# Rescheduling the side transposes and output transposes in paged decode attention, with a separate handshake for the output copies

A Trainium2 kernel in raw Bass, reviewed for correctness before it was run.

## The reference

~~~python
import jax, jax.numpy as jnp
from jax import lax
import numpy as np
D_MODEL = 1024
BATCH = 1
SEQ = 1024
DEPTH = 1
DEC_BATCH = 8
DEC_SEQ = 8
PAST_LEN = 4096
PAGE_SIZE = 128
MLA_HEADS = 8
NOPE_DIM = 64
ROPE_DIM = 32
V_DIM = 64
Q_LORA = 384
KV_LORA = 256
MLA_WIDTH = MLA_HEADS * V_DIM
MLA_SCALE = (NOPE_DIM + ROPE_DIM) ** -0.5
ROPE_THETA = 10000.0
Q_BLOCK = 128
CONV_DIM = D_MODEL // 2
CONV_WIDTH = 3
MEM_LEN = 256
X_HEADS = 4
X_HEAD_DIM = 128
X_WIDTH = X_HEADS * X_HEAD_DIM
X_SCALE = X_HEAD_DIM ** -0.5
N_BRANCH = 3
NORM_EPS = 1e-6
DEEPNORM_ALPHA = (2 * DEPTH) ** 0.25
DEEPNORM_BETA = (8 * DEPTH) ** -0.25
NEG_INF = -1e30
SPLIT_SIZES = (Q_LORA, KV_LORA, ROPE_DIM, MLA_WIDTH,
               CONV_DIM, CONV_DIM, CONV_DIM, CONV_DIM,
               X_WIDTH, X_WIDTH, N_BRANCH * D_MODEL)
IN_COLS = int(sum(SPLIT_SIZES))
SPLIT_POINTS = tuple(int(v) for v in np.cumsum(SPLIT_SIZES)[:-1])
kernel_name = "hybrid_mla_shortconv_memxattn_step"
def _rms_norm(x, g):
    xf = x.astype(jnp.float32)
    y = xf * lax.rsqrt(jnp.mean(xf * xf, axis=-1, keepdims=True) + NORM_EPS)
    return (y * g.astype(jnp.float32)).astype(x.dtype)
def _layer_norm(x, g, b):
    xf = x.astype(jnp.float32)
    mu = jnp.mean(xf, axis=-1, keepdims=True)
    var = jnp.mean(jnp.square(xf - mu), axis=-1, keepdims=True)
    y = (xf - mu) * lax.rsqrt(var + NORM_EPS)
    return (y * g.astype(jnp.float32) + b.astype(jnp.float32)).astype(x.dtype)
def _rope(x, pos):
    half = ROPE_DIM // 2
    inv_freq = ROPE_THETA ** (-jnp.arange(half, dtype=jnp.float32) * (2.0 / ROPE_DIM))
    ang = pos.astype(jnp.float32)[:, None] * inv_freq[None, :]
    shape = (ang.shape[0],) + (1,) * (x.ndim - 3) + (half,)
    cos = jnp.cos(ang).reshape(shape)
    sin = jnp.sin(ang).reshape(shape)
    xf = x.astype(jnp.float32)
    x1, x2 = xf[..., :half], xf[..., half:]
    return jnp.concatenate([x1 * cos - x2 * sin, x1 * sin + x2 * cos], axis=-1).astype(x.dtype)
def _project(h, pos, w_in, q_norm_g, kv_norm_g, w_uq, w_uk):
    b, s, _ = h.shape
    (c_q, c_kv, k_r, z_mla, conv_b, conv_c, conv_h, z_conv,
     q_x, z_x, gates) = jnp.split(h @ w_in, SPLIT_POINTS, axis=-1)
    q = (_rms_norm(c_q, q_norm_g) @ w_uq).reshape(b, s, MLA_HEADS, NOPE_DIM + ROPE_DIM)
    q_lat = jnp.einsum("bshn,chn->bshc", q[..., :NOPE_DIM], w_uk)
    q_rope = _rope(q[..., NOPE_DIM:], pos)
    c_kv = _rms_norm(c_kv, kv_norm_g)
    k_r = _rope(k_r, pos)
    pre = conv_c * conv_h
    q_x = q_x.reshape(b, s, X_HEADS, X_HEAD_DIM)
    return q_lat, q_rope, c_kv, k_r, z_mla, conv_b, pre, z_conv, q_x, z_x, gates
def _latent_attention(q_lat, q_rope, ckv, kr, q_pos, k_pos):
    scores = (jnp.einsum("bqhc,btc->bhqt", q_lat, ckv)
              + jnp.einsum("bqhr,btr->bhqt", q_rope, kr)).astype(jnp.float32) * MLA_SCALE
    mask = k_pos[None, :] <= q_pos[:, None]
    scores = jnp.where(mask, scores, NEG_INF)
    p = jax.nn.softmax(scores, axis=-1).astype(ckv.dtype)
    return jnp.einsum("bhqt,btc->bqhc", p, ckv)
def _mla_prompt(q_lat, q_rope, c_kv, k_r, w_uv):
    b, s = q_lat.shape[:2]
    nb = s // Q_BLOCK
    pos = jnp.arange(s, dtype=jnp.int32)
    def to_blocks(t):
        return jnp.moveaxis(t.reshape((b, nb, Q_BLOCK) + t.shape[2:]), 1, 0)
    def one_block(args):
        ql, qr, qp = args
        return _latent_attention(ql, qr, c_kv, k_r, qp, pos)
    o = lax.map(one_block, (to_blocks(q_lat), to_blocks(q_rope), pos.reshape(nb, Q_BLOCK)))
    o = jnp.moveaxis(o, 0, 1).reshape(b, s, MLA_HEADS, KV_LORA)
    return jnp.einsum("bshc,chv->bshv", o, w_uv).reshape(b, s, MLA_WIDTH)
def _mla_sample(q_lat, q_rope, c_kv_new, k_r_new, cache_ckv, cache_kr, layer, page_table, w_uv):
    b, s = q_lat.shape[:2]
    past = page_table.shape[1] * PAGE_SIZE
    k_pos = jnp.arange(past + s, dtype=jnp.int32)
    q_pos = past + jnp.arange(s, dtype=jnp.int32)
    def one_seq(args):
        pt, ql, qr, cn, kn = args
        ckv = jnp.concatenate([cache_ckv[layer, pt].reshape(past, KV_LORA), cn], axis=0)
        kr = jnp.concatenate([cache_kr[layer, pt].reshape(past, ROPE_DIM), kn], axis=0)
        return _latent_attention(ql[None], qr[None], ckv[None], kr[None], q_pos, k_pos)[0]
    o = lax.map(one_seq, (page_table, q_lat, q_rope, c_kv_new, k_r_new))
    return jnp.einsum("bshc,chv->bshv", o, w_uv).reshape(b, s, MLA_WIDTH)
def _short_conv(pre, prev, conv_w):
    s = pre.shape[1]
    full = jnp.concatenate([prev, pre], axis=1)
    out = sum(conv_w[k] * full[:, k:k + s] for k in range(CONV_WIDTH))
    return out, full[:, -(CONV_WIDTH - 1):]
def _mem_kv(mem, w_mk, w_mv):
    b, m, _ = mem.shape
    return ((mem @ w_mk).reshape(b, m, X_HEADS, X_HEAD_DIM),
            (mem @ w_mv).reshape(b, m, X_HEADS, X_HEAD_DIM))
def _cross_attention(q_x, mem_k, mem_v):
    b, s = q_x.shape[:2]
    scores = jnp.einsum("bshd,bmhd->bhsm", q_x, mem_k).astype(jnp.float32) * X_SCALE
    p = jax.nn.softmax(scores, axis=-1).astype(mem_v.dtype)
    return jnp.einsum("bhsm,bmhd->bshd", p, mem_v).reshape(b, s, X_WIDTH)
def _merge(h, y_mla, z_mla, y_conv, z_conv, y_x, z_x, gates,
           w_p_mla, w_p_conv, w_p_x, w_o, ln_g, ln_b):
    b, s, d = h.shape
    g = jax.nn.sigmoid(gates.astype(jnp.float32)).astype(h.dtype).reshape(b, s, N_BRANCH, d)
    m = (g[:, :, 0] * ((y_mla * jax.nn.silu(z_mla)) @ w_p_mla)
         + g[:, :, 1] * ((y_conv * jax.nn.silu(z_conv)) @ w_p_conv)
         + g[:, :, 2] * ((y_x * jax.nn.silu(z_x)) @ w_p_x))
    return _layer_norm(DEEPNORM_ALPHA * h + m @ w_o, ln_g, ln_b)
def setup_inputs(seed: int = 0) -> dict:
    key = jax.random.key(seed)
    ks = iter(jax.random.split(key, 32))
    def nrm(shape, scale=1.0):
        return jax.random.normal(next(ks), shape, jnp.float32) * scale
    n_pages = PAST_LEN // PAGE_SIZE
    n_used = DEC_BATCH * n_pages
    n_pool = n_used + n_used // 4
    page_table = jax.random.permutation(next(ks), n_pool)[:n_used].reshape(DEC_BATCH, n_pages).astype(jnp.int32)
    L = DEPTH
    return {
        "x_prompt": nrm((BATCH, SEQ, D_MODEL)),
        "x_sample": nrm((DEC_BATCH, DEC_SEQ, D_MODEL)),
        "mem_prompt": nrm((BATCH, MEM_LEN, D_MODEL)),
        "cache_ckv": nrm((L, n_pool, PAGE_SIZE, KV_LORA)),
        "cache_kr": nrm((L, n_pool, PAGE_SIZE, ROPE_DIM)),
        "cache_conv": nrm((L, DEC_BATCH, CONV_WIDTH - 1, CONV_DIM)),
        "cache_mem_k": nrm((L, DEC_BATCH, MEM_LEN, X_HEADS, X_HEAD_DIM)),
        "cache_mem_v": nrm((L, DEC_BATCH, MEM_LEN, X_HEADS, X_HEAD_DIM)),
        "page_table": page_table,
        "w_in": nrm((L, D_MODEL, IN_COLS), D_MODEL ** -0.5),
        "q_norm_g": 1.0 + nrm((L, Q_LORA), 0.01),
        "kv_norm_g": 1.0 + nrm((L, KV_LORA), 0.01),
        "w_uq": nrm((L, Q_LORA, MLA_HEADS * (NOPE_DIM + ROPE_DIM)), Q_LORA ** -0.5),
        "w_uk": nrm((L, KV_LORA, MLA_HEADS, NOPE_DIM), KV_LORA ** -0.5),
        "w_uv": nrm((L, KV_LORA, MLA_HEADS, V_DIM), KV_LORA ** -0.5),
        "conv_w": nrm((L, CONV_WIDTH, CONV_DIM), CONV_WIDTH ** -0.5),
        "w_mk": nrm((L, D_MODEL, X_WIDTH), D_MODEL ** -0.5),
        "w_mv": nrm((L, D_MODEL, X_WIDTH), D_MODEL ** -0.5),
        "w_p_mla": nrm((L, MLA_WIDTH, D_MODEL), MLA_WIDTH ** -0.5),
        "w_p_conv": nrm((L, CONV_DIM, D_MODEL), CONV_DIM ** -0.5),
        "w_p_x": nrm((L, X_WIDTH, D_MODEL), X_WIDTH ** -0.5),
        "w_o": nrm((L, D_MODEL, D_MODEL), DEEPNORM_BETA * D_MODEL ** -0.5),
        "ln_g": 1.0 + nrm((L, D_MODEL), 0.01),
        "ln_b": nrm((L, D_MODEL), 0.01),
    }
def reference(x_prompt, x_sample, mem_prompt, cache_ckv, cache_kr, cache_conv, cache_mem_k,
              cache_mem_v, page_table, w_in, q_norm_g, kv_norm_g, w_uq, w_uk, w_uv, conv_w,
              w_mk, w_mv, w_p_mla, w_p_conv, w_p_x, w_o, ln_g, ln_b):
    pos_p = jnp.arange(x_prompt.shape[1], dtype=jnp.float32)
    pos_s = PAST_LEN + jnp.arange(x_sample.shape[1], dtype=jnp.float32)
    hp, hs = x_prompt, x_sample
    ckv_p, kr_p, conv_p, memk_p, memv_p, ckv_s, kr_s, conv_s = [], [], [], [], [], [], [], []
    for l in range(DEPTH):
        (q_lat, q_rope, c_kv, k_r, z_mla, conv_b, pre, z_conv,
         q_x, z_x, gates) = _project(hp, pos_p, w_in[l], q_norm_g[l], kv_norm_g[l], w_uq[l], w_uk[l])
        y_mla = _mla_prompt(q_lat, q_rope, c_kv, k_r, w_uv[l])
        zero_prev = jnp.zeros((hp.shape[0], CONV_WIDTH - 1, CONV_DIM), pre.dtype)
        conv_out, conv_state = _short_conv(pre, zero_prev, conv_w[l])
        mem_k, mem_v = _mem_kv(mem_prompt, w_mk[l], w_mv[l])
        y_x = _cross_attention(q_x, mem_k, mem_v)
        hp = _merge(hp, y_mla, z_mla, conv_b * conv_out, z_conv, y_x, z_x, gates,
                    w_p_mla[l], w_p_conv[l], w_p_x[l], w_o[l], ln_g[l], ln_b[l])
        ckv_p.append(c_kv); kr_p.append(k_r); conv_p.append(conv_state)
        memk_p.append(mem_k); memv_p.append(mem_v)
        (q_lat, q_rope, c_kv, k_r, z_mla, conv_b, pre, z_conv,
         q_x, z_x, gates) = _project(hs, pos_s, w_in[l], q_norm_g[l], kv_norm_g[l], w_uq[l], w_uk[l])
        y_mla = _mla_sample(q_lat, q_rope, c_kv, k_r, cache_ckv, cache_kr, l, page_table, w_uv[l])
        conv_out, conv_state = _short_conv(pre, cache_conv[l], conv_w[l])
        y_x = _cross_attention(q_x, cache_mem_k[l], cache_mem_v[l])
        hs = _merge(hs, y_mla, z_mla, conv_b * conv_out, z_conv, y_x, z_x, gates,
                    w_p_mla[l], w_p_conv[l], w_p_x[l], w_o[l], ln_g[l], ln_b[l])
        ckv_s.append(c_kv); kr_s.append(k_r); conv_s.append(conv_state)
    return (hp, hs,
            jnp.stack(ckv_p), jnp.stack(kr_p), jnp.stack(conv_p),
            jnp.stack(memk_p), jnp.stack(memv_p),
            jnp.stack(ckv_s), jnp.stack(kr_s), jnp.stack(conv_s))
_drawn_inputs = setup_inputs
def setup_inputs(seed=0):
    import zlib
    import numpy as np
    out = dict(_drawn_inputs(seed))
    spreads = {}
    factors = {'cache_ckv': 8.0,
     'cache_kr': 8.0,
     'cache_mem_k': 4.407,
     'cache_mem_v': 3.513,
     'q_norm_g': 8.0,
     'kv_norm_g': 5.642,
     'w_uq': 3.374,
     'w_uk': 3.754,
     'w_p_x': 3.294,
     'ln_g': 5.643,
     'ln_b': 5.817}
    for name, (base, spread) in spreads.items():
        noise = np.random.default_rng([zlib.crc32(name.encode()), seed]).standard_normal(out[name].shape)
        drawn = base * np.exp(spread * noise) if base else spread * noise
        out[name] = __import__('jax').numpy.asarray(drawn.astype(out[name].dtype))
    for name, factor in factors.items():
        out[name] = (out[name] * factor).astype(out[name].dtype)
    return out
~~~

## The kernel before

This version passed the check below.

Parts that the change does not touch are left out, as marked.

~~~python
from contextlib import ExitStack
import numpy as np
import concourse.bass as bass
from concourse import mybir
F32 = mybir.dt.float32
F32R = mybir.dt.float32r
I32 = mybir.dt.int32
ALU = mybir.AluOpType
ACT = mybir.ActivationFunctionType
AX = mybir.AxisListType.X
P = 128
BANK = 512
TOP = 229344
D = 1024
KT = D // P
SEQ, DECB, DECS, MEM = 1024, 8, 8, 256
CONV_W = 3
NS = DECB * DECS
T = SEQ + NS
NPT = SEQ // P
NT = NPT + 1
PAST, PAGE = 4096, 128
NPAGES = PAST // PAGE
H, NOPE, ROPE, VD = 8, 64, 32, 64
QK = NOPE + ROPE
HALF = ROPE // 2
QL, KVL = 384, 256
QT, CT = QL // P, KVL // P
MLAW, CONVD, XH, XD = H * VD, D // 2, 4, 128
XW = XH * XD
LAT = QL + KVL + ROPE
MLA_SCALE = float(QK) ** -0.5
X_SCALE = float(XD) ** -0.5
EPS = 1e-6
ALPHA = 2.0 ** 0.25
NEG = -1e30
C_ZM = LAT
C_B = C_ZM + MLAW
C_C = C_B + CONVD
C_H = C_C + CONVD
C_ZC = C_H + CONVD
C_QX = C_ZC + CONVD
C_ZX = C_QX + XW
C_G = C_ZX + XW
KV_EARLY, KV_MID, DEC_SPACE = 2, 3, 61088
PIECES = [(0, 384), (384, 352), (736, 352)]
NP = len(PIECES)
PW = T // 4
KH = KT // 2
B11, T1, T3, T4, T2, B21, B22 = range(7)
GW = PW // 2
# ... lines 52 to 65 left out
def project_latents(nc, ps, a, k, at):
    m = Map(nc, k["low"])
    xs, junk = m("p1_xs", [P, 2, D]), m("p1_junk", [P, QL])
    W = LAT + XW
    m = Map(nc, k["high"])
    RAW, CUT = 7, 256
    wr = m("p1_wr", [P, RAW, LAT])
    NW = 2 * KT
# ... lines 74 to 100 left out
    SETS = 8
# ... lines 102 to 105 left out
    NGR = 4 * KH
# ... lines 107 to 111 left out
    with ExitStack() as c:
# ... lines 113 to 129 left out
        def _(sp):
            sp.dma_start(k["ident"][:, :], a["ident"]).then_inc(consts, 16)
            def w_dma(u):
                if u >= RAW:
# ... lines 134 to 402 left out
HEAD_PARTS = (2, 0, 3, 1)
# ... lines 404 to 420 left out
def make_qkv(nc, ps, a, k, at, block):
# ... lines 422 to 437 left out
    LAST = NPT
    with ExitStack() as c:
# ... lines 440 to 536 left out
        def _(act):
# ... lines 538 to 569 left out
            def head_high(n):
                act.wait_ge(h_turned, n + 1)
                src, high, _ = head_ends(n)
                for to in high:
                    last = nc.scalar.activation(to, src, ACT.Copy)
                last.then_inc(h_high, 1)
            hi(0)
# ... lines 577 to 593 left out
        def _(dve):
# ... lines 595 to 620 left out
            def head_low(n):
                dve.wait_ge(h_high, n + 1)
                src, high, low = head_ends(n)
                for to, of in zip(low, high):
                    last = dve.tensor_tensor(to, src, f32(of), ALU.subtract)
                last.then_inc(h_low, 1)
            def key_low(u):
# ... lines 628 to 642 left out
BLOCKS = [3, 0, 2, 1]
def prompt_attention(nc, ps, a, k, at, block):
# ... lines 645 to 649 left out
    PR, PT, LAG = 8, 4, 3
    QB = 2 * P
# ... lines 652 to 657 left out
    NB = len(blocks)
    units = [(h, 2 * j + e) for h, j in blocks for e in range(2)]
    NU = len(units)
    n_chunks = lambda n: units[n][1] // 4 + 1
    def turns(g):
        h = g // 4 + 1
        return [("turn", h, part) for part in ((1,), (2, 3), (0,), ())[g % 4]] if g < NB and h < H else []
    PAIRS = [[((0, 0), (0, 1)), ((0, 2), (0, 3))], [((1, 0), (2, 0))], [((2, 1), (2, 2))], [((3, 0), (3, 1))]]
    def pairs(g):
        if not 0 <= g < NB:
            return []
        return [[("chunk", g - g % 4 + b, m) for b, m in pair] for pair in PAIRS[g % 4]]
# ... lines 670 to 672 left out
    ring = []
    for g in range(NB + LAG):
        ring += chunks(g - LAG)[:2] + by_pe(g) + chunks(g - LAG)[2:]
    place = {r: p for p, r in enumerate(ring)}
    chunk_no = {r: c for c, r in enumerate([r for r in ring if r[0] == "chunk"])}
    turn_no = {r: c for c, r in enumerate([r for g in range(NB) for r in turns(g)])}
    block_end = [place[("chunk", g, j)] + 1 for g, (_, j) in enumerate(blocks)]
    def members(item):
# ... lines 681 to 684 left out
    with ExitStack() as c:
# ... lines 686 to 716 left out
        def _(pe):
            def turn(item):
# ... lines 719 to 722 left out
                for j in range(4):
                    i = (part % 2) * 4 + j
                    src = k["q"][:, i, n * QK:(n + 1) * QK]
                    last = pe.transpose(ps[0:QK, 4 + p % 2, j * P:(j + 1) * P], src, k["ident"][:, :])
                last.then_inc(turned, 1)
            def turn_probs(item):
                _, g, m = item
                p = place[item]
# ... lines 731 to 733 left out
                for x, (kt, e) in enumerate(members(item)):
                    last = pe.transpose(ps[:, 4 + p % 2, x * P:(x + 1) * P],
                                        pr[:, (2 * g + e) % PR, kt * P:(kt + 1) * P], k["ident"][:, :])
                last.then_inc(turned, 1)
            def scores(n):
                h, i = units[n]
                s, b = h % 2, 2 * (n % 2)
                if h and n % NPT == 0:
                    pe.wait_ge(lo_done, 4 * h - 1)
                elif h and n % NPT == 2:
                    pe.wait_ge(lo_done, 4 * h)
                if n >= 2:
                    pe.wait_ge(exped, n - 1)
                elif n == 0:
                    pe.wait_ge(k["h_low"], len(HEAD_PARTS))
                    pe.wait_ge(k["first_low"], 2)
# ... lines 750 to 772 left out
            behind = []
            for g in range(NB + LAG):
                if g < NB:
                    scores(2 * g)
                if not pairs(g - LAG):
                    scores(2 * g + 1)
                    for item in by_pe(g):
                        turn(item)
# ... lines 781 to 785 left out
                for x, pair in enumerate(pairs(g - LAG)):
                    for item in pair:
                        turn_probs(item)
                    if x == 0 and g < NB:
                        scores(2 * g + 1)
                    if x == 0:
                        for item in by_pe(g):
# ... lines 793 to 799 left out
        def _(act):
# ... lines 801 to 825 left out
            def keep_low(g):
# ... lines 827 to 830 left out
                nc.scalar.activation(low[:, g % 2, q0:QB], ps[VD:2 * VD, 6 + g % 2, q0:QB], ACT.Copy).then_inc(low_done, 1)
            for g in range(NB + LAG + 1):
                mine = [item for item in chunks(g - LAG) if chunk_no[item] % 2 == 0]
                if 1 <= g <= NB:
                    exp(2 * g - 1)
                if g == 1:
                    keep_keys(nc, ps, k, 6)
                    keep_keys(nc, ps, k, 7)
                for item in mine[:1]:
                    keep(item)
                if g < NB:
                    exp(2 * g)
                for item in turns(g):
# ... lines 844 to 849 left out
        def _(dve):
# ... lines 851 to 875 left out
            def join(g):
# ... lines 877 to 884 left out
                dve.tensor_tensor(out[:, q0:QB], ps[0:VD, 6 + g % 2, q0:QB], low[:, g % 2, q0:QB],
                                  ALU.add).then_inc(y_done, 1)
            for g in range(NB + LAG + 1):
                mine = [item for item in chunks(g - LAG) if chunk_no[item] % 2 == 1]
                if 1 <= g <= NB:
                    recip(2 * g - 2)
                if g < NB:
                    row_max(2 * g)
                for item in mine[:1]:
                    keep(item)
                if 1 <= g <= NB:
                    recip(2 * g - 1)
                if g < NB:
                    row_max(2 * g + 1)
                for item in turns(g):
# ... lines 900 to 911 left out
G = NPAGES // 4
NG = DECB * G
S, LAG, AHEAD, NSC, IN_FLIGHT = 4, G, 6, G + 4, 4
ROWK, NH, NAT, RAWR = 8, NG // 2, 10, 4
RPP = PAGE // ROWK
# ... lines 917 to 937 left out
KEYS_EARLY = (7, 11, 15, 19, 23, 27, 32, 32)
# ... lines 939 to 968 left out
def cross_prompt(nc, ps, a, k, at, e, clear_old):
    m = Map(nc, at)
    MT = MEM // P
# ... lines 972 to 976 left out
    PR = 4
# ... lines 978 to 985 left out
    KV_BANK, LAT_BANK, KT_BANK = ((7, 4), (5, 6)), (1, 2), (0, 3)
    units = [(4 * b + i, h) for b in range(NPT // 4) for h in range(XH) for i in range(4)]
    NU = len(units)
    k["y_x_rest"] = (*units[NU - 4], 5 + (NU // 4 - 1) % 2)
    with ExitStack() as c:
# ... lines 991 to 1025 left out
        def _(pe):
            for t in range(KT):
                for j in range(MT):
                    last = pe.transpose(ps[:, t // 2, (t % 2) * MEM + j * P:(t % 2) * MEM + (j + 1) * P],
                                        mem[:, j, t * P:(t + 1) * P], k["ident"][:, :])
                if t % 2:
                    last.then_inc(turned, 1)
# ... lines 1033 to 1045 left out
            for h in range(H):
                last = pe.transpose(ps[0:QK, 0, h * NS:(h + 1) * NS], k["q_s"][:, h * QK:(h + 1) * QK],
                                    k["ident"][0:NS, 0:NS])
            last.then_inc(q_turned, 1)
            for t in range(CT):
                for j in range(H // 2):
                    last = pe.transpose(ps[:, 5 + t, j * P:(j + 1) * P], wuk[:, t, j * P:(j + 1) * P], k["ident"][:, :])
            last.then_inc(uk_turned, 1)
            memory(0, wk_low, range(4, KT))
# ... lines 1055 to 1065 left out
            for h in range(XH):
                for j in range(MT):
                    last = pe.transpose(ps[:, KT_BANK[h // 2], (h % 2) * MEM + j * P:(h % 2) * MEM + (j + 1) * P],
                                        mkv[:, 0, j, h * P:(h + 1) * P], k["ident"][:, :])
            last.then_inc(k_turned, 1)
            memory(1, wv_low, range(6, KT))
            pe.wait_ge(lat_kept, 1)
            pe.wait_ge(kt_done, 1)
            def scores(n):
                i, h = units[n]
                if n >= 3:
                    pe.wait_ge(exped, n - 2)
                pe.matmul(ps[:, n % 3, 0:MEM], k["qx"][:, h, i * P:(i + 1) * P], kT[:, h, :],
                          start=True, stop=True).then_inc(scored, 1)
            def turn_probs(n):
                pair = n // 2
                pe.wait_ge(normed, n + 1)
                if n % 2 == 0 and pair >= 2:
                    pe.wait_ge(pt_done, pair - 1)
                for j in range(MT):
                    last = pe.transpose(ps[:, 3 + pair % 2, j * 2 * P + n % 2 * P:j * 2 * P + (n % 2 + 1) * P],
                                        pr[:, n % PR, j * P:(j + 1) * P], k["ident"][:, :])
                last.then_inc(p_turned, 1)
            def values(f):
# ... lines 1090 to 1099 left out
            for n in range(NU + 5):
                if n < NU:
                    scores(n)
                if 3 <= n < NU + 3:
                    turn_probs(n - 3)
                if n >= 8 and n % 4 == 0:
                    values(n // 4 - 2)
# ... lines 1107 to 1226 left out
X_AT = {(T4, 1): 0, (T4, 0): 1, (B22, 1): 2, (B22, 0): 3, (T2, 1): 4, (B21, 0): 5, (B21, 1): 6, (T3, 0): 7,
        (B11, 0): 8, (B11, 1): 9, (T1, 0): 10, (T1, 1): 11, (T2, 0): 12, (T3, 1): 13}
X_EARLY = [(T2, 1), (B21, 0), (B11, 0), (B11, 1), (T1, 1)]
X_PARTS = ((B11, T1, T2), (B21, T3), (B22, T4))
T_ORDER = (T1, T2, T3, T4)
X_BLOCK = 4 * KH * 2 * PW
# ... lines 1233 to 1273 left out
def decode_attention(nc, ps, a, k, at, e, late, clear_old):
    R = H * DECS
    HK = BANK // 2
    NB = KVL // 32
    raw_c, raw_r, raw_in, raw_r_in = e["raw_c"], e["raw_r"], e["raw_in"], e["raw_r_in"]
    qlat, qrope, mask, wuv = e["qlat"], e["qrope"], e["mask"], k["ukv"][:, 1]
    q_rows, q_in = e["q_rows"], e["q_in"]
    kT, rT = e["kT"], e["rT"]
    m = Map(nc, at + 8 * S * P * (NB + 1))
    sc, zero = m("p5_sc", [P, NSC, HK]), m("p5_zero", [P, HK])
    sn = m("p5_sn", [R, 2, NS])
    pt = m("p5_pt", [P, 2, 2, 2, P])
    ptn = m("p5_ptn", [NS, 2, R])
    gmax, nmax, mh = m("p5_gmax", [P, 2, G + 2]), m("p5_nmax", [P, 2]), m("p5_mh", [P, 2])
    tots, tot, rec = m("p5_tots", [P, 2, G + 1]), m("p5_tot", [P, 2]), m("p5_rec", [P, 2])
    tlow, tsum = m("p5_tlow", [R, 2]), m("p5_tsum", [R, 2])
    on, pair_id = m("p5_on", [P, KVL]), m("p5_pair_id", [P, R])
    oT = m("p5_oT", [P, CT, H, NS])
    SIDE = 4
    def bank_at(n):
        return 4 if n // S == 1 else 0
    def probs_at(p):
        return 5 + p // 2 % 2, pt[:, p // 2 % 2]
    def acc(b):
        return 0 if b == DECB - 1 else 7
    assert m.at <= k["kv_at"]
    with ExitStack() as c:
        sem = lambda n: k["sem"]("p5_" + n)
        keys_done, scored, s_done = e["keys_done"], sem("scored"), sem("s_done")
        side_turned, side_kept, cleared = sem("side_turned"), sem("side_kept"), sem("cleared")
        upper, shifted, low_max, maxed, exped = (sem("upper"), sem("shifted"), sem("low_max"), sem("maxed"),
                                                 sem("exped"))
        tot_done, tot_shift, tot_sum, rec_low, recd = (sem("tot_done"), sem("tot_shift"), sem("tot_sum"),
                                                       sem("rec_low"), sem("recd"))
        p_turned, pt_done, pv_done = sem("p_turned"), sem("pt_done"), sem("pv_done")
        o_normed, o_turned, o_placed = sem("o_normed"), sem("o_turned"), sem("o_placed")
        rest_kept = sem("rest_kept")
        y_done, q6_clear = sem("y_done"), sem("q6_clear")
        block = c.enter_context(nc.Block())
        item = lambda b, g: b * (G + 1) + g
        @block.sync
        def _(sp):
            for b in range(2, DECB):
                sp.wait_ge(scored, (b - 1) * G // S)
                load_queries(sp, k, e, b)
                if b >= DECB - KV_EARLY:
                    x = b - (DECB - KV_EARLY)
                    sp.wait_ge(keys_done, NH - 9 + 3 * x)
                    load_mem(sp, a, late["kv"][:, x], x, k["kv_early"][x])
            mid = list(range(KV_EARLY, KV_EARLY + KV_MID))
            for blk, part in X_EARLY:
                if mid and late["x_free"](blk, part) >= NG - LAG:
                    sp.wait_ge(scored, NG // S)
                    for b in mid:
                        load_mem(sp, a, late["kv_mid"][:, b - KV_EARLY], b, k["kv_early"][b])
                    mid = []
                sp.wait_ge(pv_done, late["x_free"](blk, part))
                load_x(sp, k, late, blk, part)
        @block.tensor
        def _(pe):
            def turn_side(j):
                if j:
                    pe.wait_ge(side_kept, j)
                pe.wait_ge(exped, j * (G + 1) + 1)
                last = pe.transpose(ps[0:NS, SIDE, 0:R], sn[:, j % 2, :], k["ident"][0:R, 0:R])
                if 0 < j < DECB - 1:
                    last = turn_out(j - 1)
                last.then_inc(side_turned, 1)
            def turn_out(b):
                pe.wait_ge(o_normed, b + 1)
                for t in range(CT):
                    last = pe.matmul(ps[:, SIDE, (1 + t) * R:(2 + t) * R], on[:, t * P:(t + 1) * P], pair_id[:, :],
                                     start=True, stop=True)
                return last
            def scores(n, part):
                b, new = n // G, n % G == G - S
                x = key_slot(n)
                cols = lambda i, f: ps[f * R:(f + 1) * R, bank_at(n) + i, 0:S * 64].rearrange("p (x w a) -> p x a w", x=S, a=2)
                if 0 in part:
                    pe.wait_ge(q_in[b % 2], 64 * (b // 2 + 1))
                    if n == S:
                        pe.wait_ge(rest_kept, 1)
                    else:
                        pe.wait_ge(s_done, S if n == 2 * S else item(b, n % G))
                    pe.wait_ge(keys_done, n // 2 + 2)
                for d in part:
                    for f in range(2):
                        for i in range(4):
                            rows = slice(32 * i, 32 * (i + 1))
                            last = pe.matmul(cols(i, f), q_rows[rows, b % 2, d, :],
                                             kT[rows, x:x + S, 2 * f:2 * f + 2, d, :], start=(d == 0), stop=False,
                                             tile_position=(32 * i, f * R))
                if NB - 1 not in part:
                    return
                for f in range(2):
                    for i in range(4):
                        rows = slice(32 * i, 32 * (i + 1))
                        last = pe.matmul(cols(i, f), qrope[rows, b, :], rT[rows, x:x + S, 2 * f:2 * f + 2, :],
                                         start=False, stop=not (new and i == 0 and f == 0),
                                         tile_position=(32 * i, f * R))
                if new:
                    o = ps[0:R, bank_at(n), S * 64:S * 64 + NS]
                    for t in range(CT):
                        pe.matmul(o, qlat[:, t, b, :], k["cnT"][:, t, :], start=False, stop=False)
                    last = pe.matmul(o, qrope[0:ROPE, b, :], k["krT"][:, :], start=False, stop=True)
                last.then_inc(scored, 1)
            def turn_probs(p):
                pe.wait_ge(exped, p // G * (G + 1) + 3 + p % G)
                if p >= 4:
                    pe.wait_ge(pt_done, p // 2 - 1)
                for w in range(4):
                    last = pe.transpose(ps[:, probs_at(p)[0], w * P:(w + 1) * P],
                                        sc[:, (p + w // 2) % NSC, w % 2:HK:2],
                                        k["ident"][:, :])
                last.then_inc(p_turned, 1)
            def values(n):
                b, g = n // G, n % G
                pe.wait_ge(pt_done, n // 2 + 1)
                to, held = acc(b), probs_at(n - n % 2)[1]
                if g == 0:
                    pe.wait_ge(side_kept, b + 1)
                    if 0 < b < DECB - 1:
                        pe.wait_ge(o_normed, b)
                    pe.matmul(ps[0:R, to, 0:KVL], ptn[:, b % 2, :], k["cn"][:, :], start=True, stop=False)
                for f in range(2):
                    for e in range(2):
                        last = pe.matmul(ps[e * R:(e + 1) * R, to, 0:KVL], held[:, n % 2, f, e * R:(e + 1) * R],
                                         raw_c[:, raw_slot(n // 2), 4 * (n % 2) + 2 * e + f, :], start=(g == 0 and f == 0 and e == 1),
                                         stop=(g == G - 1 and f == 1))
                last.then_inc(pv_done, 1)
            def pair(p):
                values(p)
                values(p + 1)
            pe.wait_ge(cleared, 1)
            for n in range(0, NG, S):
                p = n - LAG
                if p == 0:
                    scores(n, range(NB))
                    turn_side(0)
                    turn_probs(0)
                elif p > 0 and p % G == 0:
                    scores(n, range(NB // 2))
                    turn_side(p // G)
                    turn_probs(p)
                    scores(n, range(NB // 2, NB))
                else:
                    scores(n, range(NB))
                if p >= 0:
                    turn_probs(p + 2)
                    pair(p)
                    if p % G == 0:
                        turn_probs(p + 4)
                    pair(p + 2)
            turn_side(DECB - 1)
            turn_probs(NG - G)
            for p in range(NG - G, NG, 2):
                if p + 2 < NG:
                    turn_probs(p + 2)
                pair(p)
                if p == NG - G:
                    pe.wait_ge(side_kept, DECB)
                    turn_out(DECB - 2).then_inc(o_turned, 1)
            pe.wait_ge(o_placed, 1)
            turn_out(DECB - 1).then_inc(o_turned, 1)
            pe.wait_ge(o_placed, 2)
            for h in range(H):
                for t in range(CT):
                    last = pe.matmul(ps[0:VD, 7, h * NS:(h + 1) * NS], wuv[:, t, h * VD:(h + 1) * VD], oT[:, t, h, :],
                                     start=(t == 0), stop=(t == CT - 1))
            last.then_inc(y_done, 1)
        def out_cols(b):
            src = ps[:, SIDE, R:(1 + CT) * R].rearrange("p (t h w) -> p t h w", h=H, w=DECS)
            return [(oT[:, t, :, b * DECS:(b + 1) * DECS], src[:, t]) for t in range(CT)]
        @block.scalar
        def _(act):
            def side(j):
                act.wait_ge(side_turned, j + 1)
                last = nc.scalar.activation(ptn[:, j % 2, :], ps[0:NS, SIDE, 0:R], ACT.Copy)
                if j:
                    for to, src in out_cols(j - 1):
                        last = nc.scalar.activation(to, src, ACT.Copy)
                last.then_inc(side_kept, 1)
            def probs(p):
                bank, held = probs_at(p)
                act.wait_ge(p_turned, p // 2 + 1)
                if p >= 4:
                    act.wait_ge(pv_done, p - 2)
                nc.scalar.activation(held.rearrange("p g f w -> p (g f w)"), ps[:, bank, :],
                                     ACT.Copy).then_inc(pt_done, 1)
            def exps(b, g):
                act.wait_ge(maxed, b + 1)
                if g == -1 and b >= 2:
                    act.wait_ge(tot_done, b - 1)
                r = R if g < 0 else P
                x = sn[:, b % 2, :] if g < 0 else sc[:, (b * G + g) % NSC, :]
                nc.scalar.activation(x, x, ACT.Exp, bias=nmax[0:r, b % 2:b % 2 + 1],
                                     accum_out=tots[0:r, b % 2, g + 1:g + 2]).then_inc(exped, 1)
            def finish(b):
                act.wait_ge(pv_done, (b + 1) * G)
                act.wait_ge(recd, b + 1)
                nc.scalar.activation(on[:, :], ps[:, acc(b), 0:KVL], ACT.Copy,
                                     scale=rec[:, b % 2:b % 2 + 1]).then_inc(o_normed, 1)
            i, h, bank = k["y_x_rest"]
            nc.scalar.activation(k["y_x"][:, h, i * P:i * P + BANK], ps[:, bank, :],
                                 ACT.Copy).then_inc(rest_kept, 1)
            for b in range(DECB - 1):
                p = b * G
                for g in range(-1, 4):
                    exps(b, g)
                side(b)
                probs(p)
                exps(b, 4)
                exps(b, 5)
                probs(p + 2)
                probs(p + 4)
                exps(b, 6)
                exps(b, 7)
                probs(p + 6)
                if b < DECB - 2:
                    finish(b)
            for g in range(-1, G):
                exps(DECB - 1, g)
        @block.vector
        def _(dve):
            def keys(n):
                if n >= 2 * S:
                    dve.wait_ge(scored, (n - 2 * S) // S + 1)
                turn_key_group(dve, e, n)
                turn_key_group(dve, e, n + 1)
                turn_rotary(dve, e, n).then_inc(keys_done, 1)
            def keys_at(n):
                if n <= S:
                    return ((2 * S, 2 * S + 2), (3 * S,))[n // S]
                return [x for x in (n + AHEAD, n + AHEAD + 2) if x < NG]
            def keep_scores(n):
                b, g = n // G, n % G
                it = item(b, g)
                dve.wait_ge(scored, n // S + 1)
                if n >= NSC:
                    dve.wait_ge(p_turned, (n - NSC) // 2 + 1)
                if g == 0 and b >= 2:
                    dve.wait_ge(maxed, b - 1)
                by_row = lambda x: x.rearrange("p (i w) -> p i w", i=4)
                src = ps[:, bank_at(n):bank_at(n) + 4, n % S * 64:(n % S + 1) * 64]
                dve.tensor_tensor_reduce(by_row(sc[:, n % NSC, :]), src, by_row(zero[:, :]), 1.0, -3e38, ALU.add, ALU.max,
                                         gmax[:, b % 2, g:g + 1]).then_inc(s_done, 1)
                if g == G - 1:
                    it += 1
                    s = b % 2
                    dve.wait_ge(s_done, it)
                    if b >= 2:
                        dve.wait_ge(shifted, b - 1)
                    dve.tensor_reduce(mh[R:P, s:s + 1], gmax[R:P, s, 0:G], AX, ALU.max).then_inc(upper, 1)
                    if b >= 2:
                        dve.wait_ge(p_turned, (b - 2) * G // 2 + 1)
                    dve.tensor_tensor_reduce(sn[:, s, :], ps[0:R, bank_at(n), S * 64:S * 64 + NS], mask[:, b, :], 1.0, -3e38,
                                             ALU.add, ALU.max, gmax[0:R, s, G:G + 1]).then_inc(s_done, 1)
                    dve.wait_ge(upper, b + 1)
# ... lines 1532 to 1562 left out
            def side(j):
                dve.wait_ge(side_turned, j + 1)
                dve.tensor_copy(ptn[:, j % 2, :], ps[0:NS, SIDE, 0:R]).then_inc(side_kept, 1)
            def finish(b):
                dve.wait_ge(pv_done, (b + 1) * G)
                dve.wait_ge(recd, b + 1)
                dve.tensor_scalar(on[:, :], ps[:, acc(b), 0:KVL], rec[:, b % 2:b % 2 + 1], None, ALU.mult).then_inc(o_normed, 1)
            def place_out(b):
                dve.wait_ge(o_turned, b - DECB + 3)
                for to, src in out_cols(b):
                    last = dve.tensor_copy(to, src)
                last.then_inc(o_placed, 1)
            dve.memset(zero[:, :], 0.0)
            dve.tensor_copy(pair_id[0:R, :], k["ident"][0:R, 0:R])
            dve.tensor_copy(pair_id[R:P, :], k["ident"][R:P, R:P])
            dve.memset(tots[:, :, :], 0.0).then_inc(cleared, 1)
            dve.wait_ge(cleared, 1)
            for n in range(0, NG, S):
                p = n - LAG
                if p >= 0 and p % G == S:
# ... lines 1583 to 1590 left out
            side(DECB - 1)
            for p in range(NG - G, NG, 2):
                probs(p)
                if p == NG - G:
                    finish(DECB - 2)
                if p == NG - G + 2:
                    place_out(DECB - 2)
                if p == NG - G + 4:
                    total(DECB - 1)
            finish(DECB - 1)
            place_out(DECB - 1)
            dve.wait_ge(pv_done, NG)
            q6 = late["q"]
            dve.memset(q6[:, :, :, :], 0.0).then_inc(q6_clear, 1)
# ... lines 1605 to 1608 left out
        def _(pool):
# ... lines 1610 to 1616 left out
            fetch(RAWR)
            for n in range(0, NG, S):
                pool.wait_ge(scored, n // S + 1)
                fetch(n // 2 + 5)
                fetch(n // 2 + 6)
            clear_old()
BRANCHES = (2, 0, 1)
# ... lines 1624 to 1632 left out
NGRP, NPROD, NW, RAW, RST = 24, 7, 3, 3, 7
X_OF = (B11, T1, T2, B21, T3, B22, T4)
A11, S1, S2, A12, S3, S4, A22 = range(NPROD)
NQ1 = NGRP * NPROD
NJ = 3 * KT
NQ = NQ1 + NJ
# ... lines 1639 to 1701 left out
def w_sum(dve, e, g, i):
    n = 2 * g
    first, second = e["sums"]
    if i == S1:
# ... lines 1706 to 1709 left out
        op = dve.tensor_tensor(first[:, :, :], raw_half(e, n, 1), raw_half(e, n + 1, 1), ALU.add)
    elif i == S2:
        if g:
            dve.wait_ge(e["w_lo"], NPROD * (g - 1) + S4 + 1)
        dve.wait_ge(e["s_done"], 4 * g + 1)
        op = dve.tensor_tensor(second[:, :, :], first[:, :, :], raw_half(e, n, 0), ALU.subtract)
    elif i == S3:
        dve.wait_ge(e["w_lo"], NPROD * g + S1 + 1)
        dve.wait_ge(e["s_done"], 4 * g + 2)
# ... lines 1719 to 1733 left out
def cross_decode(nc, ps, a, k, at, e):
    m = Map(nc, e["kv_rest"])
    FIRST = KV_EARLY + KV_MID
# ... lines 1737 to 1739 left out
    MT = MEM // P
    R = P // XH
# ... lines 1742 to 1755 left out
    with ExitStack() as c:
# ... lines 1757 to 1785 left out
        def _(pe):
            def turn(b):
# ... lines 1788 to 1791 left out
                for h in range(XH):
                    for j in range(MT):
                        last = pe.transpose(ps[:, 2 * (b % 2) + h // 2, (h % 2) * MEM + j * P:(h % 2) * MEM + (j + 1) * P],
                                            kv(b)[:, 0, j, h * P:(h + 1) * P], k["ident"][:, :])
                last.then_inc(k_turned, 1)
            def scores(b):
                pe.wait_ge(kt_low, b + 1)
                pe.wait_ge(kt_high, b + 1)
# ... lines 1800 to 1804 left out
                last.then_inc(scored, 1)
            def turn_probs(b):
                pe.wait_ge(exped, b + 1)
                if b:
                    pe.wait_ge(pt_done, b)
                for j in range(MT):
                    last = pe.transpose(ps[:, 5, j * P:(j + 1) * P], pr[:, b % 2, j * P:(j + 1) * P], k["ident"][:, :])
                last.then_inc(p_turned, 1)
            def values(b):
# ... lines 1814 to 1821 left out
                last.then_inc(o_done, 1)
            def turn_out(b):
                pe.wait_ge(o_kept, b + 1)
                if not b:
                    pe.wait_ge(y_copied, 1)
                if b:
                    pe.wait_ge(y_kept, b)
                pe.transpose(ps[:, 7, 0:P], o[:, b % 2, :], k["ident"][:, :]).then_inc(o_turned, 1)
            def turn_conv():
                pe.wait_ge(got, 16 * (1 + CONV_W))
                pe.wait_ge(kt_low, DECB - 1)
                for j in range(4):
                    last = pe.transpose(ps[:, 0, j * 2 * DECB:(j + 1) * 2 * DECB], cc[:, j * P:(j + 1) * P],
                                        k["ident"][0:2 * DECB, 0:2 * DECB])
                last.then_inc(cc_turned, 1)
            for r in range(DECB + 4):
                in_step(((r, turn), (r - 1, scores), (r - 2, turn_probs), (r - 3, values), (r - 4, turn_out)))
                if r == DECB + 1:
                    turn_conv()
# ... lines 1841 to 1914 left out
def merge(nc, ps, a, k, e):
# ... lines 1916 to 1954 left out
    GATES = kinds.index("gate")
    n_slots = {"c": 0, "h": 1, "b": 1, "z": 2, "gate": 0}
    slot0 = [4 * sum(n_slots[kind] for kind in kinds[:g]) for g in range(NGRP)]
    USED = slot0[GATES]
    CHAIN = (0, 1, 0, 2, 0, 1, 0)
    STARTS = (A11, S1, A12)
# ... lines 1961 to 1973 left out
    NPC = NJ * NP
    BANK_OF = (0, 1, 6, 7, 4, 5, 2, 3)
    with ExitStack() as c:
# ... lines 1977 to 1999 left out
        def wait_slot(eng, g, o, second=0):
            s = slot_of(g, o, second)
            if kinds[g] != "gate":
                if s >= RST:
                    eng.wait_ge(used, s - RST + 1)
            elif s < RST:
                eng.wait_ge(used, USED)
            else:
# ... lines 2008 to 2136 left out
        def _(pe):
            def product(g, i):
# ... lines 2139 to 2144 left out
                if i == A11 and g >= 2:
                    pe.wait_ge(c21_kept, g - 1)
                elif i == S1 and g:
                    pe.wait_ge(added[2], g)
                elif i == S2:
                    pe.wait_ge(kept[0], g + 1)
                elif i == A12 and g:
                    pe.wait_ge(added[0], g)
                elif i == S3:
                    pe.wait_ge(kept[2], g + 1)
                elif i == S4:
                    pe.wait_ge(kept[1], g + 1)
                elif i == A22:
                    pe.wait_ge(added[1], g + 1)
                pe.wait_ge(w_hi, q + 1)
# ... lines 2160 to 2172 left out
            for p in range(NJ):
# ... lines 2174 to 2177 left out
                for n, (t0, tn) in enumerate(PIECES):
                    g = NP * p + n
                    if g == 0:
                        pe.wait_ge(c21_kept, NGRP - 1)
                        pe.wait_ge(added[0], NGRP)
                    elif g == 4:
                        pe.wait_ge(added[2], NGRP)
                    elif g == 6:
                        pe.wait_ge(added[1], NGRP)
                        pe.wait_ge(c21_kept, NGRP)
                    elif g >= 8:
                        pe.wait_ge(freed, g - 7)
                    for t in range(KH):
# ... lines 2191 to 2198 left out
            for i in range(NT):
                r = rows(i)
                if i == 0:
                    pe.wait_ge(freed, NPC - 6)
                elif i == 1:
                    pe.wait_ge(freed, NPC)
                    for j in range(4):
                        last = pe.transpose(ps[0:2 + 2 * DECB, 7, j * P:(j + 1) * P], st[:, j, :], k["ident"][:, :])
                    last.then_inc(st_turned, 1)
                else:
# ... lines 2209 to 2231 left out
        def _(act):
# ... lines 2233 to 2252 left out
            def u_high(bi, j):
                if bi == 0:
                    act.wait_ge(prod_done, NQ1 - NPROD + S1 + 1)
                elif bi == 1:
                    act.wait_ge(prod_done, NQ1 - NPROD + S3 + 1)
                else:
# ... lines 2259 to 2523 left out
def hybrid_step(nc, a):
    with ExitStack() as c:
        ps = c.enter_context(nc.psum_tensor("ps", [P, 8, BANK], F32))
        keep = Map(nc, (nc.sbuf_base + 63) // 32 * 32)
        sems = []
        def sem(name):
            sems.append(nc.alloc_semaphore(name=name))
# ... lines 2531 to 2534 left out
        stored = [c.enter_context(nc.semaphore(f"stored{j}")) for j in range(5)]
        kv_early = [c.enter_context(nc.semaphore(f"kv_early{b}")) for b in range(KV_EARLY + KV_MID)]
        k = {"ident": keep("ident", [P, P]), "sem": sem, "stored": stored, "kv_early": kv_early}
        k["t_kept"] = nc.dram_tensor("t_kept", [4, P, KH, 2 * PW], F32).ap()
        k["x_kept"] = [[nc.dram_tensor(f"x_kept{x}_{j}", [P, KH, 2 * PW], F32).ap() for j in range(2)]
                       if x in (B11, B21, B22) else [None, k["t_kept"][x - 1]] for x in range(7)]
        k["g_kept"] = nc.dram_tensor("g_kept", [3, KT, P, T], F32).ap()
        k["u_kept"] = nc.dram_tensor("u_kept", [4, P, T], F32).ap()
        k["q_kept"] = nc.dram_tensor("q_kept", [DECB, 32, KVL // 32, H * DECS], F32).ap()
# ... lines 2544 to 2583 left out
def tables():
    pos = np.zeros((NT, P), np.float32)
    pos[:NPT] = np.arange(SEQ, dtype=np.float32).reshape(NPT, P)
    pos[NPT, :NS] = np.tile(PAST + np.arange(DECS, dtype=np.float32), DECB)
# ... lines 2588 to 2602 left out
_INS = ["x_prompt", "x_sample", "mem_prompt", "cache_ckv", "cache_kr", "cache_conv", "cache_mem_k", "cache_mem_v",
        "page_table", "w_in", "q_norm_g", "kv_norm_g", "w_uq", "w_uk", "w_uv", "conv_w", "w_mk", "w_mv", "w_p_mla",
        "w_p_conv", "w_p_x", "w_o", "ln_g", "ln_b"]
_OUTS = [("y_p", (1, SEQ, D)), ("y_s", (DECB, DECS, D)), ("new_ckv_p", (1, 1, SEQ, KVL)),
# ... lines 2607 to 2609 left out
def kernel(**inputs):
# ... lines 2611 to 2616 left out
    for name, x in arrays.items():
        a[name] = nc.dram_tensor(name, x.shape, mybir.dt.from_np(x.dtype), kind="ExternalInput").ap()
    for name, shape in _OUTS:
        a[name] = nc.dram_tensor(name, shape, F32, kind="ExternalOutput").ap()
# ... lines 2621 to 2624 left out
~~~

## The change

The change splits `turn_side`, which used to transpose the new-token probabilities and the previous sequence's normalised output under one semaphore, into two steps. The side transpose and the first probability transpose of the next sequence now run right after the last value products of the current one. Each group of scores is then issued whole, none in two halves. The previous output is transposed later, before the next sequence's first value products, and ScalarE copies it out in a new `keep_out` step guarded by `mid_turned` and `mid_kept`.

~~~diff
--- before.py
+++ after.py
@@ -1306,9 +1306,9 @@
         tot_done, tot_shift, tot_sum, rec_low, recd = (sem("tot_done"), sem("tot_shift"), sem("tot_sum"),
                                                        sem("rec_low"), sem("recd"))
         p_turned, pt_done, pv_done = sem("p_turned"), sem("pt_done"), sem("pv_done")
         o_normed, o_turned, o_placed = sem("o_normed"), sem("o_turned"), sem("o_placed")
-        rest_kept = sem("rest_kept")
+        rest_kept, mid_turned, mid_kept = sem("rest_kept"), sem("mid_turned"), sem("mid_kept")
         y_done, q6_clear = sem("y_done"), sem("q6_clear")
         block = c.enter_context(nc.Block())
         item = lambda b, g: b * (G + 1) + g
         @block.sync
@@ -1334,12 +1334,9 @@
             def turn_side(j):
                 if j:
                     pe.wait_ge(side_kept, j)
                 pe.wait_ge(exped, j * (G + 1) + 1)
-                last = pe.transpose(ps[0:NS, SIDE, 0:R], sn[:, j % 2, :], k["ident"][0:R, 0:R])
-                if 0 < j < DECB - 1:
-                    last = turn_out(j - 1)
-                last.then_inc(side_turned, 1)
+                pe.transpose(ps[0:NS, SIDE, 0:R], sn[:, j % 2, :], k["ident"][0:R, 0:R]).then_inc(side_turned, 1)
             def turn_out(b):
                 pe.wait_ge(o_normed, b + 1)
                 for t in range(CT):
                     last = pe.matmul(ps[:, SIDE, (1 + t) * R:(2 + t) * R], on[:, t * P:(t + 1) * P], pair_id[:, :],
@@ -1406,27 +1403,25 @@
                 values(p + 1)
             pe.wait_ge(cleared, 1)
             for n in range(0, NG, S):
                 p = n - LAG
+                scores(n, range(NB))
                 if p == 0:
-                    scores(n, range(NB))
                     turn_side(0)
                     turn_probs(0)
-                elif p > 0 and p % G == 0:
-                    scores(n, range(NB // 2))
-                    turn_side(p // G)
-                    turn_probs(p)
-                    scores(n, range(NB // 2, NB))
-                else:
-                    scores(n, range(NB))
                 if p >= 0:
                     turn_probs(p + 2)
+                    if p % G == 0 and 0 < p // G < DECB - 1:
+                        if p // G > 1:
+                            pe.wait_ge(mid_kept, p // G - 1)
+                        turn_out(p // G - 1).then_inc(mid_turned, 1)
                     pair(p)
                     if p % G == 0:
                         turn_probs(p + 4)
                     pair(p + 2)
-            turn_side(DECB - 1)
-            turn_probs(NG - G)
+                    if p % G:
+                        turn_side(p // G + 1)
+                        turn_probs(p + S)
             for p in range(NG - G, NG, 2):
                 if p + 2 < NG:
                     turn_probs(p + 2)
                 pair(p)
@@ -1447,13 +1442,14 @@
         @block.scalar
         def _(act):
             def side(j):
                 act.wait_ge(side_turned, j + 1)
-                last = nc.scalar.activation(ptn[:, j % 2, :], ps[0:NS, SIDE, 0:R], ACT.Copy)
-                if j:
-                    for to, src in out_cols(j - 1):
-                        last = nc.scalar.activation(to, src, ACT.Copy)
-                last.then_inc(side_kept, 1)
+                nc.scalar.activation(ptn[:, j % 2, :], ps[0:NS, SIDE, 0:R], ACT.Copy).then_inc(side_kept, 1)
+            def keep_out(b):
+                act.wait_ge(mid_turned, b + 1)
+                for to, src in out_cols(b):
+                    last = nc.scalar.activation(to, src, ACT.Copy)
+                last.then_inc(mid_kept, 1)
             def probs(p):
                 bank, held = probs_at(p)
                 act.wait_ge(p_turned, p // 2 + 1)
                 if p >= 4:
@@ -1484,8 +1480,10 @@
                 probs(p)
                 exps(b, 4)
                 exps(b, 5)
                 probs(p + 2)
+                if b:
+                    keep_out(b - 1)
                 probs(p + 4)
                 exps(b, 6)
                 exps(b, 7)
                 probs(p + 6)
~~~

## The check

The check is the build for the chip, then a run in the instruction-level simulator with its race detector on. The run must end, and the outputs must be finite and agree with the reference within bounds. The ways it can end:

A. it passes
B. a data race: two accesses to the same memory (SBUF, PSUM or DRAM) that nothing orders, a PSUM bank conflict among them
C. a semaphore race: a wait that different increments can meet, or an increment or clear that is not ordered with a wait and can change what the wait sees
D. deadlock or hang: instructions wait on each other for ever, whether the build finds the cycle, the simulator stops, or the run times out
E. NaN or inf turns up in an output or on the way
F. wrong values: finite, but they differ from the reference by more than the check allows
G. a read of memory that was never written or still holds another tile's data, or an access out of bounds
H. the build refuses the kernel: no space, an operand or instruction that the hardware rules do not allow, or a check of the builder such as low-precision accumulation
I. the chip stops the program with an error

## The review, before the run

**Constants.** G = 8, S = 4, LAG = 8, NG = 64 and DECB = 8, so `p` steps by 4 and `p % G` is 0 or 4.

**Coverage, safe.**
- `turn_side(0)` runs at p=0, and `turn_side(p // G + 1)` at p=4,12,…,52 gives 1..7.
- `turn_probs` keeps the order 0,2,4,…,62, so every `p_turned` threshold keeps its meaning.
- `turn_out(0..5)` runs at p=8,…,48, giving six `mid_turned`. `keep_out(0..5)` runs at b=1..6, giving six `mid_kept`. Outputs 6 and 7 still go through `o_turned`/`place_out`.

**Deadlock, none found.**
- `turn_side(b)` needs `exps(b,-1)`. That needs `finish(b-1)`, with `pv_done >= 8b` (already issued), and `maxed`. The scores for `maxed` were issued at the head of the same PE trip.
- `keep_out(b-1)` precedes `probs(8b+4)` on ACT. PE issues `turn_out(b-1)` before `pair(8b)` and `turn_probs(8b+4)`, so neither side waits on the other's later work.
- The tail works: `exps(7,-1)` follows ACT's b=6 trip, whose waits are met at p=48 and p=52.

**Buffers, safe.**
- `on` is single. `finish(b+1)` waits for `pv_done` of values issued after `turn_out(b)`.
- `sn` reuse waits for `p_turned` of `turn_probs(8(b-2))`, still behind `turn_side(b-2)`.
- `pt` and banks 5 and 6 keep their `pt_done`/`pv_done` guards.
- ACT's `oT` writes precede `exps(7,-1)`, which PE awaits before the final product.

**Bank 4 (SIDE), the place to distrust.** Three of the accesses that share it:
- the side transpose writes partitions 0–63, columns 0–63;
- `turn_out` writes all 128 partitions, columns 64–191;
- ACT reads both parts.

*`turn_side(b+1)` against `keep_out(b-1)`.* It is ordered: `exps(b+1,-1)` follows `keep_out(b-1)` on ACT, and PE waits for that `exped` count.

*`turn_out(b-1)` against ACT's `side(b)`.* The old code issued both PE writes before one `side_turned`, so ACT read only after both. Now PE raises `side_turned` after the transpose alone and reaches `turn_out(b-1)` later. The waits in between, for b=1, are:
- `turn_probs(8)`: `exped >= 12`, which is `exps(1,1)`, and `pt_done >= 3`.
- `scores(16)`: `s_done >= 18`, `keys_done >= 10` and `q_in`. None of these depends on `side(1)`.
- `turn_probs(10)`: `exped >= 14`, which is `exps(1,3)`, and `pt_done >= 4`, which is `probs(6)`.
- `turn_out(0)`: `o_normed >= 1`, which is `finish(0)`, before batch 1's exponentials. There is no `mid_kept` wait at b=1, and for larger b it covers only `keep_out(b-2)`.

ACT runs `exps(1,3)`, then `side(1)`, then `probs(8)`. Every wait above is met by `exps(1,3)` at the latest, one instruction before `side(1)`. The first wait that covers it is in `values`, inside `pair(p)`, and `turn_out` is issued before `pair(p)`.

So PE may write bank 4, quadrants 0–3, while ACT reads bank 4, quadrants 0–1. The bytes are disjoint, but the Trainium skill's PSUM page makes bank × quadrant the unit of collision and says different columns still collide. The pattern recurs for b=1..6. The final `turn_out(DECB - 2)` has an explicit `pe.wait_ge(side_kept, DECB)`; the moved call has no counterpart.

In likely timing the four transposes of `turn_probs(8b+2)` let the short copy finish first. A detector that looked only at bytes or actual overlap would then stay quiet, but nothing in the code orders the two.

**Numerics.** The products and copies are the same, so values should not change. Two extra semaphores are a small allocation risk.

Chances: A 28%, B 64%, C 2%, D 3%, E 0.5%, F 1%, G 0.5%, H 1%, I 0%.

Forecast: B

## The result

The version failed with a data race.

~~~text
PsumBankConflict: PSUM bank conflict (core 0): PE WRITE(ps) and the earlier Activation READ(ps) both use PSUM bank 4, partitions 0-31, and nothing orders them: the earlier instruction is Activation instruction #386 and engine PE is only synchronized with Activation instructions through #385. Two engines may not access one 2048-byte PSUM bank within the same 32-partition quadrant at the same time, reads included and whether or not their bytes overlap (here partitions 0-63 on Activation and 0-127 on PE): the bank is one single-ported RAM per partition and the hardware does not arbitrate. On trn2 the NEFF runs to completion and NRT reports TRAINIUM_NC_ERROR_TYPE_PSUM_COLLISION (NRT_EXEC_COMPLETED_WITH_ERR, code 1004), a colliding read can return corrupted data and a colliding Activation or DVE write is mostly dropped; measured for every pairing of a PE write, an Activation read or write and a DVE read or write in one block, clean across quadrants and across banks. Order the two with a semaphore wait, or put them on different banks. (neuron-cc's scheduler fences such pairs, in a pass concourse does not run; Tile serializes the accesses to each PSUM bank.)
Prior Instruction I-7740 : ACT Activation wait:S[p5_side_turned]>=2 out=[dt.float32@p5_ptn_5795_set+64:[[128, 64], [1, 64]]] in=[dt.float32@ps_set+2048:[[4096, 64], [1, 64]], 0, 1, 0] func=ActivationFunctionType.Copy  update:S[p5_side_kept]++1
Current Instruction I-6329 :  PE Matmult wait:S[p5_o_normed]>=1 out=[dt.float32@ps_set+2112:[[4096, 128], [1, 64]]] in=[dt.float32@p5_pair_id_5805_set:[[64, 128], [1, 64]], dt.float32@p5_on_5804_set:[[256, 128], [1, 128]]] start_tensor_calc=True stop_tensor_calc=True tile_size=(128, 128) tile_position=(0, 0) 
~~~

## The repair

A later version passed the same check. Against the failing version:

~~~diff
--- before.py
+++ after.py
@@ -1328,18 +1328,20 @@
                         load_mem(sp, a, late["kv_mid"][:, b - KV_EARLY], b, k["kv_early"][b])
                     mid = []
                 sp.wait_ge(pv_done, late["x_free"](blk, part))
                 load_x(sp, k, late, blk, part)
         @block.tensor
         def _(pe):
             def turn_side(j):
                 if j:
                     pe.wait_ge(side_kept, j)
+                if j >= 2:
+                    pe.wait_ge(mid_kept, j - 1)
                 pe.wait_ge(exped, j * (G + 1) + 1)
                 pe.transpose(ps[0:NS, SIDE, 0:R], sn[:, j % 2, :], k["ident"][0:R, 0:R]).then_inc(side_turned, 1)
             def turn_out(b):
                 pe.wait_ge(o_normed, b + 1)
                 for t in range(CT):
                     last = pe.matmul(ps[:, SIDE, (1 + t) * R:(2 + t) * R], on[:, t * P:(t + 1) * P], pair_id[:, :],
                                      start=True, stop=True)
                 return last
             def scores(n, part):
@@ -1405,20 +1407,19 @@
             for n in range(0, NG, S):
                 p = n - LAG
                 scores(n, range(NB))
                 if p == 0:
                     turn_side(0)
                     turn_probs(0)
                 if p >= 0:
                     turn_probs(p + 2)
                     if p % G == 0 and 0 < p // G < DECB - 1:
-                        if p // G > 1:
-                            pe.wait_ge(mid_kept, p // G - 1)
+                        pe.wait_ge(side_kept, p // G + 1)
                         turn_out(p // G - 1).then_inc(mid_turned, 1)
                     pair(p)
                     if p % G == 0:
                         turn_probs(p + 4)
                     pair(p + 2)
                     if p % G:
                         turn_side(p // G + 1)
                         turn_probs(p + S)
             for p in range(NG - G, NG, 2):
~~~

## Which parts matter

Each of these was run through the same check:

- only the part of the repair at lines 1337 to 1337 (from `pe.wait_ge(exped, j * (G + 1) + 1)`) of the failing version: failed with a data race, as before
- only the part of the repair at lines 1414 to 1415 (from `if p // G > 1:`) of the failing version: passed the check

## Why

**The fault.** PSUM bank 4 (`SIDE`) holds two results. `turn_side(j)` transposes into partitions 0–63, columns 0–63. `turn_out(b)` writes all 128 partitions, columns 64–191. ScalarE's `side(j)` reads the first part. The byte ranges are disjoint, but the bank and quadrants 0 and 1 are shared.

Before the change, for j from 1 to 6, `turn_side(j)` issued both writes and put a single `last.then_inc(side_turned, 1)` on the last of them. ScalarE therefore read only after both writes. The change puts `side_turned` on the transpose alone and moves `turn_out` to a later place:

`turn_out(p // G - 1).then_inc(mid_turned, 1)`

ScalarE may now be reading in `side(b)` when PE reaches `turn_out(b - 1)`.

**The order of events.** The prior instruction waits for `p5_side_turned` >= 2. Given `act.wait_ge(side_turned, j + 1)`, it is `side(1)`. The current instruction waits for `p5_o_normed` >= 1, so it is `turn_out(0)`. Its output at 2112 is 4 × 512 + 64, which is bank 4, column 64. The trip is n=16, p=8.

- `turn_probs(10)`, just before it, waits for `exped` >= 9 + 3 + 2 = 14.
- The first sequence gives nine increments, so the fourteenth is `exps(1, 3)`.
- On ScalarE the next call after `exps(1, 3)` is `side(1)`.

This matches the message: PE is synchronised through #385 and the read is #386. The wait `pe.wait_ge(o_normed, b + 1)` is met by `finish(0)`, which is earlier still.

A wait that covers `side(1)` is `pe.wait_ge(side_kept, b + 1)` in `values`. It stands in `pair(p)`, after `turn_out`.

The guard that the change added, `pe.wait_ge(mid_kept, p // G - 1)`, is skipped at p=8. For larger p it covers `keep_out(b - 2)`, which ScalarE issues one trip before `side(b)`. By reading, the same gap recurs up to p=48; the check stopped at the first case.

**The repair.** The decisive line is `pe.wait_ge(side_kept, p // G + 1)`, in place of the conditional `mid_kept` wait. At p=8 it asks for 2, the value that `side(1)` itself raises on completion. Applied alone, this part passed.

It cures the fault, because PE now cannot write bank 4 before that read is complete. It adds no cycle: `side(b)` follows `exps(b, 3)` on ScalarE, which PE has already waited for in `turn_probs(p + 2)`, and its own wait is met by the transpose that PE issued in the trip before. `values` asks for the same count a little later in any case.

Dropping the `mid_kept` wait is safe for the same reason. `keep_out(b - 2)` precedes `side(b)` on ScalarE, so the `side_kept` count covers it.

The other part, `pe.wait_ge(mid_kept, j - 1)` in `turn_side`, has nothing to do with this failure. Alone it failed as before. Without it the version passed, because `turn_side(j)` already waits for `exps(j, -1)`, which ScalarE issues after `keep_out(j - 2)`.

**Not settled.** The message says that nothing orders the two accesses. It does not say that they overlapped in time, or that any value came out wrong.

## On a chip

It can do harm if the two accesses overlap in time: the Trainium skill's PSUM page reports that a TensorE write and a ScalarE read in one bank and quadrant raise `PSUM_COLLISION` (status 1004) even on disjoint columns, and that the colliding reader mostly gets wrong data. Here the reader fills `ptn`, which feeds the value products. Whether the accesses would overlap on a chip is not shown; the short copy may finish first.

## The review in hindsight

The review named the letter, the two instructions and the bank. The step that decided it was to compare `turn_out(b-1)` with `side(b)` rather than only with the new `keep_out`, and to list every PE wait between the side transpose and the moved call.

Its finding that all of them are "met by `exps(1,3)` at the latest, one instruction before `side(1)`" agrees with the tool's #385 against #386. It then applied the bank × quadrant rule instead of stopping at disjoint columns, and it pointed to the final `turn_out(DECB - 2)` as the sibling that does have `pe.wait_ge(side_kept, DECB)`.

Its judgement that `turn_side(b+1)` is ordered after `keep_out(b-1)` was also borne out: the repair's extra wait there was not needed to pass. No real flaw shows.

## What to carry to other kernels

When two writes that shared one semaphore increment are split, list every access by another engine to that PSUM bank and quadrant again. The old increment may have been the only thing that kept the second write ahead of a reader of the first. A new handshake for the moved write covers its own reader and need not cover the neighbour's, and disjoint columns do not help. Count the waits between the two places, and check that one of them covers the neighbour's read and comes before the write, not just after it.
